# A change to a kernel

A Trainium2 kernel in Tile. Each change is traced through the code before it is run; then its result is given, and at the end why.

## The inputs

From the reference program:

~~~python
D_MODEL = 2048
BATCH = 1
SEQ = 512
DEPTH = 2
D_MIX = D_MODEL
HEAD_DIM = 128
N_HEADS_A = 8
N_HEADS_B = 8
D_A = N_HEADS_A * HEAD_DIM
D_B = N_HEADS_B * HEAD_DIM
IDX_HEADS = 16
IDX_DIM = 64
TOPK_MAX = 256
Q_BLOCK = 128
RET_CHUNK = 128
N_BUCKETS = 32
MAX_EXACT = 16
MAX_DISTANCE = 128
ROPE_BASE = 10000.0
EPS = 1e-6
IN_SIZES = (D_A, HEAD_DIM, HEAD_DIM, D_A, IDX_HEADS * IDX_DIM, IDX_DIM, IDX_HEADS, D_B, D_B, D_B, D_B)
N_IN = 2 * D_A + 2 * HEAD_DIM + IDX_HEADS * IDX_DIM + IDX_DIM + IDX_HEADS + 4 * D_B
kernel_name = "hymba_dsa_retnet_hybrid"
_drawn_inputs = setup_inputs
def setup_inputs(seed: int = 0) -> dict:
    key = jax.random.key(seed)
    ks = jax.random.split(key, 12)
    f32 = jnp.float32
    x = jax.random.normal(ks[0], (BATCH, SEQ, D_MODEL), f32)
    c = jax.random.normal(ks[1], (BATCH, D_MODEL), f32)
    positions = jnp.broadcast_to(jnp.arange(SEQ, dtype=jnp.int32)[None, :], (BATCH, SEQ))
    rel_bias = 0.5 * jax.random.normal(ks[2], (N_BUCKETS, N_HEADS_A), f32)
    norm_gain = 1.0 + 0.05 * jax.random.normal(ks[3], (DEPTH, D_MODEL), f32)
    w_mod = 0.5 * D_MODEL ** -0.5 * jax.random.normal(ks[4], (DEPTH, D_MODEL, 3 * D_MODEL), f32)
    b_mod = 0.02 * jax.random.normal(ks[5], (DEPTH, 3 * D_MODEL), f32)
    w_in = D_MODEL ** -0.5 * jax.random.normal(ks[6], (DEPTH, D_MODEL, N_IN), f32)
    q_norm_gain = 1.0 + 0.05 * jax.random.normal(ks[7], (DEPTH, HEAD_DIM), f32)
    k_norm_gain = 1.0 + 0.05 * jax.random.normal(ks[8], (DEPTH, HEAD_DIM), f32)
    ret_norm_gain = 1.0 + 0.05 * jax.random.normal(ks[9], (DEPTH, D_B), f32)
    w_out = D_MIX ** -0.5 * jax.random.normal(ks[10], (DEPTH, D_MIX, D_MODEL), f32)
    return {"x": x, "c": c, "positions": positions, "rel_bias": rel_bias,
            "norm_gain": norm_gain, "w_mod": w_mod, "b_mod": b_mod, "w_in": w_in,
            "q_norm_gain": q_norm_gain, "k_norm_gain": k_norm_gain,
            "ret_norm_gain": ret_norm_gain, "w_out": w_out}
def setup_inputs(seed=0):
    import zlib
    import numpy as np
    out = dict(_drawn_inputs(seed))
    spreads = {}
    factors = {'rel_bias': 3.762,
     'norm_gain': 2.748,
     'b_mod': 2.718,
     'q_norm_gain': 8.0,
     'k_norm_gain': 8.0,
     'ret_norm_gain': 5.435}
    for name, (base, spread) in spreads.items():
        noise = np.random.default_rng([zlib.crc32(name.encode()), seed]).standard_normal(out[name].shape)
        drawn = base * np.exp(spread * noise) if base else spread * noise
        out[name] = __import__('jax').numpy.asarray(drawn.astype(out[name].dtype))
    for name, factor in factors.items():
        out[name] = (out[name] * factor).astype(out[name].dtype)
    return out
~~~

## The kernel

This version passes the check below.

~~~python
import math
from collections import deque
from contextlib import ExitStack
import numpy as np
import concourse.bass as bass
import concourse.tile as tile
from concourse import mybir
from concourse._compat import with_exitstack
F32 = mybir.dt.float32
F32R = mybir.dt.float32r
BF = mybir.dt.bfloat16
I32 = mybir.dt.int32
AF = mybir.ActivationFunctionType
OP = mybir.AluOpType
PSUM = bass.MemoryType.PSUM
DRAM = bass.MemoryType.DRAM
AX = mybir.AxisListType
P = 128
T = 512
NB = T // P
D = 2048
KT = D // P
DEPTH = 2
HA = 8
HB = 8
N_IN = 7504
QA, KA, VA, GA, QI, KI, WI, QB, KB, VB, GB = (
    0, 1024, 1152, 1280, 2304, 3328, 3392, 3408, 4432, 5456, 6480)
EPS = 1e-6
NEG = -1e30
REPL = -3e38
TOPK = 128
GBUFS = 27
BUD = 4.0
MWBUFS = 6
BUD0 = 3.0
DEBUG = False
C_ID, C_CAUS, C_INV, C_THR, C_BLK, C_ONE, C_END = 0, 128, 256, 257, 258, 262, 390
R_B, R_G, R_RG, R_QG, R_KG, R_C, R_END = 0, 48, 64, 72, 73, 74, 90
def shape_constants():
    cst = np.zeros((P, C_END), np.float32)
    cst[:, C_ID:C_ID + P] = np.eye(P, dtype=np.float32)
    q = np.arange(P)
    cst[:, C_CAUS:C_CAUS + P] = np.where(q[None, :] <= q[:, None], 0.0, NEG)
    half = 64
    inv = np.power(10000.0, -np.arange(half, dtype=np.float64) / half).astype(np.float32)
    cst[:, C_INV] = np.concatenate([inv, inv])
    thr = [-3e38] + [float(r) for r in range(1, 17)]
    for k in range(1, 16):
        thr.append(float(math.ceil(16.0 * 2.0 ** (3.0 * k / 16.0) - 1e-9)))
    cst[:, C_THR] = np.tile((np.array(thr, np.float64) - 0.5).astype(np.float32), 4)
    for t in range(4):
        cst[32 * t:32 * t + 32, C_BLK + t] = 1.0
    cst[:, C_ONE:C_ONE + P] = 1.0
    dec = np.zeros((HB, P, T), np.float32)
    f = np.arange(T)[None, :] - np.arange(P)[:, None]
    for h in range(HB):
        lg = math.log1p(-2.0 ** (-5.0 - h))
        dec[h] = np.where(f >= 0, np.exp(lg * np.maximum(f, 0)) * P ** -0.5, 0.0)
    dec = np.concatenate([dec, dec[:, :, :256], np.zeros((HB, P, P), np.float32), dec[:, :, :P]], axis=2)
    return cst, dec
class Group:
    def __init__(self, W, cols, kper, kind, nt, act, evac, pool="pj", pre=None, post=None, name="", kr=(0, KT)):
        self.W, self.cols, self.kper, self.kind, self.nt = W, cols, kper, kind, nt
        self.act, self.evac, self.pool, self.pre, self.post, self.name = act, evac, pool, pre, post, name
        self.N = sum(w for _, w in cols)
        self.k0, self.k1 = kr
        self.nch = (self.k1 - self.k0) // kper
        self.ps = None
@with_exitstack
def hybrid_trunk(ctx, tc, x, c, positions, rel_bias, norm_gain, w_mod, b_mod, w_in,
                 q_norm_gain, k_norm_gain, ret_norm_gain, w_out, cst_d, dec_d, out):
    nc = tc.nc
    arena = ctx.enter_context(tc.tile_pool(name="arena", bufs=1))
    ring = ctx.enter_context(tc.tile_pool(name="ring", bufs=3))
    gen = ctx.enter_context(tc.tile_pool(name="gen", bufs=GBUFS))
    small = ctx.enter_context(tc.tile_pool(name="small", bufs=1))
    psum = ctx.enter_context(tc.tile_pool(name="psum", bufs=4, space=PSUM))
    dram = ctx.enter_context(tc.tile_pool(name="dram", bufs=1, space=DRAM))
    ctx.enter_context(tc.manual_schedule(engines={mybir.EngineType.Pool}))
    mm = nc.tensor.matmul
    act = nc.scalar.activation
    stt = nc.vector.scalar_tensor_tensor
    tt = nc.vector.tensor_tensor
    ts = nc.vector.tensor_scalar
    dma = nc.sync.dma_start
    def G(name, dt=F32):
        return gen.tile([P, T], dt, name=name, tag="g")
    def MW():
        return gen.tile([P, T], F32, name="mw", tag="mw", bufs=MWBUFS)
    def PX(name):
        return psum.tile([P, T], F32, name=name, tag="px")
    def A(i, name, dt=F32):
        return arena.tile([P, T], dt, name=name, tag=f"A{i}")
    def sm(name, n, tag=None, bufs=1, dt=F32):
        return small.tile([P, n], dt, name=name, tag=tag or name, bufs=bufs)
    def f(a):
        return a.bitcast(F32)
    def transposed(o, i, idn):
        nc.tensor.transpose(o, i, idn)
    cst = sm("cst", C_END)
    dma(cst, cst_d)
    ident = cst[:, C_ID:C_ID + P]
    caus = cst[:, C_CAUS:C_CAUS + P]
    ones = cst[:, C_ONE:C_ONE + P]
    eps = sm("eps", 1)
    nc.vector.memset(eps, EPS)
    zero = sm("zero", P)
    nc.vector.memset(zero, 0.0)
    xs_d = [dram.tile([KT, P, T], F32, name=f"xs{l}") for l in range(DEPTH)]
    bias_d = dram.tile([NB, P, HA, T], F32, name="bias_d")
    parT = []
    for l in range(DEPTH):
        rows = G("rows")
        dma(rows[R_B:R_G, :P], b_mod[l].rearrange("(a b) -> a b", b=P))
        dma(rows[R_G:R_RG, :P], norm_gain[l].rearrange("(a b) -> a b", b=P))
        dma(rows[R_RG:R_QG, :P], ret_norm_gain[l].rearrange("(a b) -> a b", b=P))
        dma(rows[R_QG:R_KG, :P], q_norm_gain[l:l + 1])
        dma(rows[R_KG:R_C, :P], k_norm_gain[l:l + 1])
        dma(rows[R_C:R_END, :P], c[0].rearrange("(a b) -> a b", b=P))
        ps = PX("pp")
        transposed(ps[:, :R_END], rows[:R_END, :P], ident[:R_END, :R_END])
        pt = sm(f"parT{l}", R_END)
        nc.vector.tensor_copy(pt, ps[:, :R_END])
        parT.append(pt)
    cs = sm("cs", KT)
    act(cs, parT[0][:, R_C:R_END], AF.Silu)
    gqk = []
    for l in range(DEPTH):
        g = sm(f"gqk{l}", 1)
        ts(g, parT[l][:, R_QG:R_KG], parT[l][:, R_KG:R_C], P ** -0.5, op0=OP.mult, op1=OP.mult)
        gqk.append(g)
    shiftT = [sm(f"shift{l}", KT) for l in range(DEPTH)]
    AT = [sm(f"A{l}", KT) for l in range(DEPTH)]
    gateT = [sm(f"gate{l}", KT) for l in range(DEPTH)]
    tasks = deque()
    flags = set()
    def spawn(g):
        tasks.append(g)
    def fill(budget):
        spent = 0.0
        for g in list(tasks):
            if spent >= budget:
                break
            while True:
                r = next(g, None)
                if r is None:
                    tasks.remove(g)
                    break
                cost, again = r
                spent += cost
                if not again or spent >= budget:
                    break
    def need(flag):
        n = 0
        while flag not in flags:
            n += 1
            assert n < 10000 and tasks, flag
            fill(1e9)
        if n:
            print("drained for", flag, n)
    stream = []
    wf, whl = {}, {}
    st = {"dma": 0, "split": 0, "i": 0}
    def load_chunk(i):
        g, ch = stream[i]
        t = ring.tile([P, 1024], F32, name="wf", tag="wf")
        v = t[:, :g.kper * g.N].rearrange("p (k n) -> p k n", n=g.N)
        o = 0
        for c0, w in g.cols:
            src = g.W[(g.k0 + ch * g.kper) * P:(g.k0 + (ch + 1) * g.kper) * P, c0:c0 + w]
            dma(v[:, :, o:o + w], src.rearrange("(k p) n -> p k n", p=P))
            o += w
        wf[i] = t
    def split_chunk(i):
        g, ch = stream[i]
        n = g.kper * g.N
        t = wf.pop(i)
        h = ring.tile([P, 1024], F32R, name="wh", tag="wh")
        lo = ring.tile([P, 1024], F32R, name="wl", tag="wl")
        act(h[:, :n], t[:, :n], AF.Copy)
        tt(lo[:, :n], t[:, :n], f(h[:, :n]), op=OP.subtract)
        whl[i] = (h, lo)
    def ahead(nd, ns):
        while st["dma"] < min(nd, len(stream)):
            load_chunk(st["dma"])
            st["dma"] += 1
        while st["split"] < min(ns, len(stream)):
            split_chunk(st["split"])
            st["split"] += 1
    def step(budget=3.0, modn=2):
        i = st["i"]
        st["i"] += 1
        g, ch = stream[i]
        first, last = ch == 0, ch == g.nch - 1
        ahead(i + 5, i + 3)
        if g.pre:
            g.pre(ch)
        for _ in range(modn):
            next(modgen, None)
        if not last:
            fill(budget)
        if first:
            g.ps = [psum.tile([P, T], F32, name=f"pj{n}", tag=g.pool) for n in range(g.nt)]
        wh, wl = whl.pop(i)
        for n in range(g.nt):
            for kk in range(g.kper):
                k = g.k0 + ch * g.kper + kk
                ah, al = g.act(k)
                s0, s1 = k == g.k0, k == g.k1 - 1
                if g.kind == "t":
                    o = kk * g.N + n * P
                    mm(g.ps[n], wh[:, o:o + P], ah, start=s0, stop=False)
                    mm(g.ps[n], wh[:, o:o + P], al, start=False, stop=False)
                    mm(g.ps[n], wl[:, o:o + P], ah, start=False, stop=s1)
                else:
                    q = g.ps[n][:, :g.N]
                    o = kk * g.N
                    mm(q, ah[:, n * P:(n + 1) * P], wh[:, o:o + g.N], start=s0, stop=False)
                    mm(q, ah[:, n * P:(n + 1) * P], wl[:, o:o + g.N], start=False, stop=False)
                    mm(q, al[:, n * P:(n + 1) * P], wh[:, o:o + g.N], start=False, stop=s1)
            if last:
                g.evac(n, g.ps[n])
        if g.post:
            g.post(ch)
        if last:
            g.ps = None
            fill(budget)
            if DEBUG:
                print(i, g.name, [t.__name__ for t in tasks])
    def mod_finish(l, acc, dsts):
        ps = PX("pm")
        for j in range(4):
            mm(ps[:, j:j + 1], acc[:, j * P:(j + 1) * P], ones[:, :1], start=True, stop=True)
        for kind, col, j in dsts:
            n = 1 if len(dsts) == 4 else 4
            if kind == 0:
                tt(shiftT[l][:, col:col + n], ps[:, j:j + n], parT[l][:, R_B + col:R_B + col + n], op=OP.add)
            elif kind == 1:
                t = sm("mt", 4, bufs=2)
                tt(t[:, :n], ps[:, j:j + n], parT[l][:, R_B + KT + col:R_B + KT + col + n], op=OP.add)
                stt(AT[l][:, col:col + n], t[:, :n], 1.0, parT[l][:, R_G + col:R_G + col + n],
                    op0=OP.add, op1=OP.mult)
            else:
                tt(gateT[l][:, col:col + n], ps[:, j:j + n],
                   parT[l][:, R_B + 2 * KT + col:R_B + 2 * KT + col + n], op=OP.add)
    def mod_add(acc, w, rt):
        if rt == 0:
            ts(acc, w, cs[:, 0:1], None, op0=OP.mult)
        else:
            stt(acc, w, cs[:, rt:rt + 1], acc, op0=OP.mult, op1=OP.add)
    mod0 = {}
    def mod0_load(p, rt):
        w = MW()
        r = w_mod[0][rt * P:(rt + 1) * P, :]
        src = r[:, :2 * D].rearrange("p (s n) -> p s n", s=2)[:, :, 256 * p:256 * p + 256]
        dma(w.rearrange("p (s n) -> p s n", s=2), src)
        return w
    def mod0_run(p, r0, r1):
        if r0 == 0:
            mod0[p] = G("macc")
        for rt in range(r0, r1):
            mod_add(mod0[p], mod0_load(p, rt), rt)
    def mod0_end(p):
        mod_finish(0, mod0.pop(p), [(0, 2 * p, 0), (0, 2 * p + 1, 1), (1, 2 * p, 2), (1, 2 * p + 1, 3)])
    def mod_rest():
        blocks = [(0, b) for b in range(8, 12)] + [(1, b) for b in (0, 4, 1, 5, 2, 6, 3, 7, 8, 9, 10, 11)]
        seq = [(l, b, rt) for l, b in blocks for rt in range(KT)]
        tiles = {}
        AHEAD = 4
        def load(j):
            if j < len(seq):
                l, b, rt = seq[j]
                tiles[j] = MW()
                dma(tiles[j], w_mod[l][rt * P:(rt + 1) * P, 512 * b:512 * b + 512])
        for j in range(AHEAD):
            load(j)
        pend = None
        for j, (l, b, rt) in enumerate(seq):
            load(j + AHEAD)
            if rt == 0:
                acc = G("macc")
            mod_add(acc, tiles.pop(j), rt)
            if pend and rt == 3:
                mod_finish(*pend)
                pend = None
            if rt == KT - 1:
                pend = (l, acc, [(b // 4, 4 * (b % 4), 0)])
                flags.add(("mod", l, b // 4, b % 4))
            yield
        mod_finish(*pend)
        yield
    modgen = iter(())
    Hh, Hl = {}, {}
    def make_h(l, k, xt, rstd):
        u = G("u")
        stt(u, xt, AT[l][:, k:k + 1], rstd, op0=OP.mult, op1=OP.mult)
        hh = arena.tile([P, T], F32R, name="hh", tag=f"H{k}")
        hl = arena.tile([P, T], F32R, name="hl", tag=f"L{k}")
        act(hh, u, AF.Identity, bias=shiftT[l][:, k:k + 1])
        stt(hl, u, shiftT[l][:, k:k + 1], f(hh), op0=OP.add, op1=OP.subtract)
        Hh[k], Hl[k] = hh, hl
    def put_y(k, yt):
        hh = arena.tile([P, T], F32R, name="yh", tag=f"H{k}")
        hl = arena.tile([P, T], F32R, name="yl", tag=f"L{k}")
        act(hh, yt, AF.Copy)
        tt(hl, yt, f(hh), op=OP.subtract)
        Hh[k], Hl[k] = hh, hl
    def hact(k):
        return Hh[k], Hl[k]
    def make_rstd(ssq):
        ps = PX("prs")
        for j in range(NB):
            mm(ps[:, j:j + 1], ssq[:, j * P:(j + 1) * P], ones[:, :1], start=True, stop=True)
        r = sm("rcol", NB)
        act(r, ps[:, :NB], AF.Sqrt, bias=eps, scale=1.0 / D)
        nc.vector.reciprocal(r, r)
        pb = PX("prb")
        for j in range(NB):
            mm(pb[:, j * P:(j + 1) * P], r[:, j:j + 1].to_broadcast([P, P]), ident, start=True, stop=True)
        return pb
    def add_sq(ssq, xt, k):
        if k == 0:
            act(ssq, xt, AF.Square)
        else:
            q = G("sq")
            act(q, xt, AF.Square)
            tt(ssq, ssq, q, op=OP.add)
    X = {}
    state = {}
    def start_x():
        xt_in = {}
        for q in range(4):
            for j in range(NB):
                t = G("xin")
                dma(t, x[j * P:(j + 1) * P, q * T:(q + 1) * T])
                xt_in[j, q] = t
        ssq = G("ssq")
        for k in range(KT):
            ps = PX("pxt")
            q, o = divmod(k, 4)
            for j in range(NB):
                transposed(ps[:, j * P:(j + 1) * P], xt_in[j, q][:, o * P:(o + 1) * P], ident)
            X[k] = A(k, "xT")
            act(X[k], ps, AF.Copy)
            add_sq(ssq, X[k], k)
            dma(xs_d[0][k], X[k])
        state["rstd"] = make_rstd(ssq)
    def make_h0(k):
        hv = G("hv")
        hh = arena.tile([P, T], F32R, name="hh", tag=f"H{k}")
        hl = arena.tile([P, T], F32R, name="hl", tag=f"L{k}")
        act(hh, X[k], AF.Identity, bias=shiftT[0][:, k:k + 1], scale=AT[0][:, k:k + 1])
        act(hv, X[k], AF.Identity, bias=shiftT[0][:, k:k + 1], scale=AT[0][:, k:k + 1])
        tt(hl, hv, f(hh), op=OP.subtract)
        Hh[k], Hl[k] = hh, hl
    def pre_l0(ch):
        if ch < 7:
            mod0_run(ch + 1, 0, KT // 2)
        mod0_end(ch)
        for k in (2 * ch, 2 * ch + 1):
            tt(X[k], X[k], state["rstd"], op=OP.mult)
            make_h0(k)
        if ch < 7:
            mod0_run(ch + 1, KT // 2, KT)
        if ch == 7:
            X.clear()
    def pre_l1(ch):
        if ch == 0:
            make_h(1, 0, X[0], state["rstd"])
            make_h(1, 1, X[1], state["rstd"])
        if ch < 7:
            for k in (2 * ch + 2, 2 * ch + 3):
                make_h(1, k, X[k], state["rstd"])
        if ch == 7:
            X.clear()
    tab = {}
    def rot_tables():
        pi_ = G("posi", I32)
        dma(pi_, bass.AP(tensor=positions.tensor, offset=positions.offset, ap=[[0, P], [1, T]]))
        pos = G("pos")
        nc.vector.tensor_copy(pos, pi_)
        tab["pos"] = pos
        flags.add("pos")
        yield 0.6, False
        ang, n, r = G("ang"), G("nn"), G("rr")
        ts(ang, pos, cst[:, C_INV:C_INV + 1], None, op0=OP.mult)
        magic = 12582912.0
        ts(n, ang, 1.0 / (2 * math.pi), magic, op0=OP.mult, op1=OP.add)
        ts(n, n, magic, None, op0=OP.subtract)
        c1 = 6.28125
        c2 = float(np.float32(2 * math.pi - c1))
        c2 = float(np.frombuffer((np.frombuffer(np.float32(c2).tobytes(), np.uint32) & np.uint32(0xFFFFF000)).tobytes(), np.float32)[0])
        c3 = 2 * math.pi - c1 - c2
        stt(r, n, -c1, ang, op0=OP.mult, op1=OP.add)
        yield 2.0, False
        stt(r, n, -c2, r, op0=OP.mult, op1=OP.add)
        stt(r, n, -c3, r, op0=OP.mult, op1=OP.add)
        lim = 3.1415925
        ts(ang, r, lim, -lim, op0=OP.min, op1=OP.max)
        sin = sm("sin", T)
        cos = sm("cos", T)
        act(sin[0:64], ang[0:64], AF.Sin, scale=-1.0)
        act(sin[64:128], ang[64:128], AF.Sin)
        yield 1.5, False
        ts(r, r, math.pi / 2, None, op0=OP.add)
        ts(n, r, math.pi, -2 * math.pi, op0=OP.is_gt, op1=OP.mult)
        tt(r, r, n, op=OP.add)
        ts(r, r, lim, -lim, op0=OP.min, op1=OP.max)
        act(cos, r, AF.Sin)
        tab["sin"], tab["cos"] = sin, cos
        flags.add("rot")
        yield 1.8, False
    def bias_tables():
        rb = sm("rb", 2 * HA)
        nc.vector.memset(rb[:, HA:], 0.0)
        for tl in range(4):
            dma(rb[32 * tl:32 * tl + 32, :HA], rel_bias)
            dma(rb[32 * tl + 1:32 * tl + 32, HA:], rel_bias[:31])
        top = sm("top", 1)
        dma(top, bass.AP(tensor=rel_bias.tensor, offset=rel_bias.offset + 31 * HA, ap=[[0, 16], [1, HA], [1, 1]]))
        ts(top, top, 0.5, None, op0=OP.mult)
        pos = tab["pos"]
        pt = sm("pt", P)
        p4 = pos.rearrange("p (m l) -> p l m", l=4)
        for tl in range(4):
            ts(pt[32 * tl:32 * tl + 32, :], p4[32 * tl:32 * tl + 32, tl, :],
               cst[32 * tl:32 * tl + 32, C_THR:C_THR + 1], None, op0=OP.subtract)
        bd = sm("bd", 32)
        tt(rb[:, :HA], rb[:, :HA], rb[:, HA:], op=OP.subtract)
        for tl in range(4):
            ts(bd[:, tl * HA:(tl + 1) * HA], rb[:, :HA], cst[:, C_BLK + tl:C_BLK + tl + 1], 0.5,
               op0=OP.mult, op1=OP.mult)
        parts = []
        for i in range(3):
            b = sm(f"bd{i}", 32, dt=BF)
            nc.vector.tensor_copy(b, bd)
            if i < 2:
                tt(bd, bd, b, op=OP.subtract)
            parts.append(b)
        yield 1.5, False
        def indicators(j, q):
            w = P * (j + 1)
            ind = []
            for i in range(2):
                t = gen.tile([P, 2 * T], BF, name="ind", tag="g")
                for u in range(2):
                    col = 32 * j + 4 * q + 2 * i + u
                    v = t[:, u * T:u * T + w]
                    act(v, pos[:, :w], AF.Sign, bias=pt[:, col:col + 1], scale=-1.0)
                    ind.append(v)
            return ind
        for j in range(NB):
            w = P * (j + 1)
            for q in range(8):
                ind = indicators(j, q)
                ps = PX("pb")
                for i in range(3):
                    for tau in range(4):
                        mm(ps[32 * tau:32 * tau + 32, :w], parts[i], ind[tau],
                           start=i == 0, stop=i == 2, tile_position=(0, 32 * tau))
                bt = G("bt")
                ts(bt[:, :w], ps[:, :w], top, None, op0=OP.add)
                dma(bias_d[j].rearrange("(q r) h s -> q (r h) s", q=8)[q][:, :w], bt[:, :w])
                yield 0.0, False
        flags.add("bias")
    def layer(l):
        W_in, W_out = w_in[l], w_out[l]
        first = l == 0
        L = {}
        def evac_s(j, ps):
            if j == 0:
                L["VH"], L["VL"] = G("vah", F32R), G("val", F32R)
                L["KT"], L["KI2"] = G("ktok"), G("ki2")
                L["WI"] = sm("wi", NB * 16, bufs=1)
                L["ssk"] = sm("ssk", NB)
            s = slice(j * P, (j + 1) * P)
            act(L["KT"][:, s], ps[:, 0:P], AF.Copy)
            act(L["VH"][:, s], ps[:, P:2 * P], AF.Copy)
            nc.vector.tensor_copy(L["KI2"][:, j * P:j * P + 64], ps[:, 256:320])
            tt(L["VL"][:, s], ps[:, P:2 * P], f(L["VH"][:, s]), op=OP.subtract)
            nc.vector.tensor_copy(L["WI"][:, j * 16:(j + 1) * 16], ps[:, 320:336])
            nc.vector.tensor_copy(L["KI2"][:, j * P + 64:(j + 1) * P], L["KI2"][:, j * P:j * P + 64])
            if j == NB - 1:
                spawn(s_task())
        def s_task():
            ki2, kt, ssk = L["KI2"], L["KT"], L["ssk"]
            scr = G("scr")
            for j in range(NB):
                act(scr[:, :P], kt[:, j * P:(j + 1) * P], AF.Square, accum_out=ssk[:, j:j + 1])
            rk = sm("rk", NB)
            act(rk, ssk, AF.Sqrt, bias=eps, scale=1.0 / P)
            nc.vector.reciprocal(rk, rk)
            for j in range(NB):
                ts(kt[:, j * P:(j + 1) * P], kt[:, j * P:(j + 1) * P], rk[:, j:j + 1], None, op0=OP.mult)
            ps = PX("pki")
            for j in range(NB):
                transposed(ps[:, j * P:(j + 1) * P], ki2[:, j * P:(j + 1) * P], ident)
            L["KIH"], L["KIL"] = G("kih", F32R), G("kil", F32R)
            act(L["KIH"], ps, AF.Copy)
            tt(L["KIL"], ps, f(L["KIH"]), op=OP.subtract)
            acc = {}
            for j in range(1, NB):
                a = G("iacc")
                nc.gpsimd.memset(a[:, :j * P], 0.0)
                nc.gpsimd.tensor_copy(a[:, j * P:(j + 1) * P], caus)
                acc[j] = a
            L["acc"] = acc
            flags.add(("ki", l))
            yield 2.5, False
            ps = PX("pka")
            for j in range(NB):
                transposed(ps[:, j * P:(j + 1) * P], kt[:, j * P:(j + 1) * P], ident)
            L["KH"], L["KL"] = G("kh", F32R), G("kl", F32R)
            act(L["KH"], ps, AF.Copy, scale=gqk[l])
            stt(L["KL"], ps, gqk[l], f(L["KH"]), op0=OP.mult, op1=OP.subtract)
            flags.add(("ka", l))
            yield 0.6, False
        SAB = {}
        def evac_qi(base):
            def ev(n, ps):
                nt = base + n
                sa = A(2 * nt, "sa", F32R)
                sb = A(2 * nt + 1, "sb", F32R)
                act(sa[0:64], ps[0:64], AF.Copy)
                act(sb[64:128], ps[64:128], AF.Copy)
                tt(sa[64:128], ps[0:64], f(sa[0:64]), op=OP.subtract)
                tt(sb[0:64], ps[64:128], f(sb[64:128]), op=OP.subtract)
                SAB[nt] = (sa, sb)
                spawn(idx_task(nt))
            return ev
        done_idx = []
        def idx_task(nt):
            while ("ki", l) not in flags:
                yield 0.0, False
            sa, sb = SAB.pop(nt)
            for j in range(1, NB):
                w = P * (j + 1)
                jb = slice(j * P, (j + 1) * P)
                pp = [PX("pdot"), PX("pdot")]
                for hd, s in enumerate((sa, sb)):
                    mm(pp[hd][:, :w], s[:, jb], L["KIH"][:, :w], start=True, stop=False)
                for hd, s in enumerate((sa, sb)):
                    r = slice(64 * hd, 64 * hd + 64)
                    mm(pp[hd][:, :w], s[r, jb], L["KIL"][r, :w], start=False, stop=True)
                a = L["acc"][j]
                for hd in range(2):
                    r = G("relu")
                    act(r[:, :w], pp[hd][:, :w], AF.Relu)
                    c0 = j * 16 + 2 * nt + hd
                    stt(a[:, :w], r[:, :w], L["WI"][:, c0:c0 + 1], a[:, :w], op0=OP.mult, op1=OP.add)
                yield 2 * (w + 66) / 960, False
            done_idx.append(nt)
            if len(done_idx) == 8:
                flags.add(("idx", l))
                spawn(topk_task())
        def topk_task():
            L["mask"] = {0: caus}
            for j in range(1, NB):
                w = P * (j + 1)
                a = L["acc"][j]
                m8 = sm("m8", 8, bufs=2)
                for r in range(TOPK // 8):
                    nc.vector.max(m8, a[:, :w])
                    nc.vector.match_replace(a[:, :w], m8, a[:, :w], REPL)
                    yield 2 * (w + 66) / 960, True
                ts(a[:, :w], a[:, :w], -2e38, NEG, op0=OP.is_ge, op1=OP.mult)
                L["mask"][j] = a
            flags.add(("mask", l))
            yield 0.3, False
        vc = {}
        def evac_vb(half):
            def ev(j, ps):
                m = sm("vm", 4, bufs=2)
                v4 = ps.rearrange("p (h e) -> p h e", e=P)
                nc.vector.tensor_reduce(m, v4, axis=AX.X, op=OP.add)
                ts(m, m, 1.0 / P, None, op0=OP.mult)
                t = G("vc")
                tt(t.rearrange("p (h e) -> p h e", e=P), v4,
                   m.unsqueeze(2).to_broadcast([P, 4, P]), op=OP.subtract)
                vc[half, j] = t
            return ev
        def evac_qk(g):
            got = {}
            def ev(n, ps):
                if n == 0 and first:
                    need("rot")
                if n == 0 and g == 0:
                    need(("idx", l))
                b = A(2 * n, "rb_")
                t = A(8 + 2 * g + n, "ra_") if 2 * g + n < 8 else G("ra_")
                act(b[0:64], ps[64:128], AF.Copy)
                act(b[64:128], ps[0:64], AF.Copy)
                tt(t, ps, tab["cos"], op=OP.mult)
                got[n] = (b, t)
                if n == 3:
                    spawn(rot_task(g, got))
            return ev
        def rot_task(g, got):
            hl = {}
            for n in (0, 2, 1, 3):
                b, t = got.pop(n)
                tt(b, b, tab["sin"], op=OP.mult)
                tt(t, t, b, op=OP.add)
                hi = A(2 * n, "rh", F32R)
                lo = A(2 * n + 1, "rl", F32R)
                act(hi, t, AF.Copy)
                tt(lo, t, f(hi), op=OP.subtract)
                hl[n] = (hi, lo)
                if n == 2:
                    spawn(ret_task(2 * g, hl[0], hl[2]))
                if n == 3:
                    spawn(ret_task(2 * g + 1, hl[1], hl[3]))
                yield 1.8, n in (0, 1)
        def ret_task(h, q, k):
            (qh, ql), (kh, kl) = q, k
            while h > 0 and ("sc", l, h - 1) not in flags:
                yield 0.0, False
            dk, dk2 = G("dec"), G("dec2")
            dma(dk, dec_d[h][:, :T])
            dma(dk2, dec_d[h][:, T:])
            vh, vl = G("vh", F32R), G("vl", F32R)
            o = (h % 4) * P
            for j in range(NB):
                v = vc[h // 4, j][:, o:o + P]
                act(vh[:, j * P:(j + 1) * P], v, AF.Copy)
                tt(vl[:, j * P:(j + 1) * P], v, f(vh[:, j * P:(j + 1) * P]), op=OP.subtract)
            yield 0.8, True
            S = {}
            def scores(ps, o, j, c0):
                n = T - c0
                kb = slice(j * P, (j + 1) * P)
                dst = ps[:, o:o + n]
                mm(dst, kh[:, kb], qh[:, c0:], start=True, stop=False)
                mm(dst, kh[:, kb], ql[:, c0:], start=False, stop=False)
                mm(dst, kl[:, kb], qh[:, c0:], start=False, stop=True)
            def split(ps, d, width):
                s, sh, sl = G("s"), G("sh", F32R), G("sl", F32R)
                tt(s[:, :width], ps[:, :width], d[:, :width], op=OP.mult)
                act(sh[:, :width], s[:, :width], AF.Copy)
                tt(sl[:, :width], s[:, :width], f(sh[:, :width]), op=OP.subtract)
                return sh, sl
            ps = PX("psc")
            scores(ps, 0, 0, 0)
            a = split(ps, dk, T)
            S[0] = (a, 0)
            ps = PX("psc")
            scores(ps, 0, 1, P)
            a = split(ps, dk, 384)
            S[1] = (a, 0)
            yield 2.2, False
            ps = PX("psc")
            scores(ps, 0, 2, 2 * P)
            scores(ps, 256, 3, 2 * P)
            a = split(ps, dk2, T)
            S[2], S[3] = (a, 0), (a, 256)
            flags.add(("sc", l, h))
            yield 1.1, False
            ps = PX("pret")
            for j in range(NB):
                (sh, sl), o = S[j]
                n = max(T - j * P, 256)
                vb = slice(j * P, (j + 1) * P)
                dst = ps[:, T - n:]
                mm(dst, vh[:, vb], sh[:, o:o + n], start=j == 0, stop=False)
                mm(dst, vh[:, vb], sl[:, o:o + n], start=False, stop=False)
                mm(dst, vl[:, vb], sh[:, o:o + n], start=False, stop=j == NB - 1)
            sq = G("rsq")
            act(sq, ps, AF.Square)
            y = A(8 + h, "ret")
            act(y, ps, AF.Copy)
            yield 0.1, False
            ps = PX("pvar")
            mm(ps, ones, sq, start=True, stop=True)
            act(sq, ps, AF.Sqrt, bias=eps, scale=1.0 / P)
            r = G("rinv")
            nc.vector.reciprocal(r, sq)
            yield 4.3, False
            stt(y, y, parT[l][:, R_RG + h:R_RG + h + 1], r, op0=OP.mult, op1=OP.mult)
            Y[8 + h] = y
            flags.add(("ret", l, h))
            yield 0.6, False
        Y = {}
        def evac_qa(g):
            got = {}
            def ev(n, ps):
                h = 4 * g + n
                if n == 0:
                    need(("sc", l, HB - 1))
                qh = A(h, "qh", F32R)
                ql = A(4 + n, "ql", F32R) if g == 0 else G("ql", F32R)
                sq = G("qsq")
                act(qh, ps, AF.Copy)
                act(sq, ps, AF.Square)
                tt(ql, ps, f(qh), op=OP.subtract)
                got[n] = (qh, ql, sq)
                if n == 3:
                    spawn(rq_task(g, got))
            return ev
        def rq_task(g, got):
            while ("mask", l) not in flags or "bias" not in flags:
                yield 0.0, False
            ps = PX("prq")
            for n in range(4):
                sq = got[n][2]
                for j in range(NB):
                    mm(ps[:, 4 * n + j:4 * n + j + 1], sq[:, j * P:(j + 1) * P], ones[:, :1],
                       start=True, stop=True)
            rq = sm("rq", 16, bufs=2)
            act(rq, ps[:, :16], AF.Sqrt, bias=eps, scale=1.0 / P)
            nc.vector.reciprocal(rq, rq)
            for n in range(4):
                spawn(att_task(4 * g + n, got[n][0], got[n][1], rq[:, 4 * n:4 * n + 4]))
            got.clear()
            yield 0.2, False
        def att_task(h, qh, ql, rq):
            bt = {}
            for key, js in (("a", (0, 1)), ("b", (2,)), ("c", (3,))):
                t = G("bias")
                o = 0
                for j in js:
                    w = P * (j + 1)
                    dma(t[:, o:o + w], bias_d[j][:, h, :w])
                    bt[j] = (t, o)
                    o += w
            yield 0.0, False
            while h > 0 and ("att1", l, h - 1) not in flags:
                yield 0.0, False
            Lt = {}
            def logits(ps, o, j):
                w = max(P * (j + 1), 256)
                qb = slice(j * P, (j + 1) * P)
                dst = ps[:, o:o + w]
                mm(dst, qh[:, qb], L["KH"][:, :w], start=True, stop=False)
                mm(dst, qh[:, qb], L["KL"][:, :w], start=False, stop=False)
                mm(dst, ql[:, qb], L["KH"][:, :w], start=False, stop=True)
            def soft(j, ps, o):
                t, bo = bt[j]
                w = P * (j + 1)
                v = t[:, bo:bo + w]
                mx, su = sm("mx", 1, bufs=6), sm("su", 1, bufs=6)
                stt(v, ps[:, o:o + w], rq[:, j:j + 1], v, op0=OP.mult, op1=OP.add)
                nc.vector.tensor_tensor_reduce(v, v, L["mask"][j][:, :w], scale=1.0, scalar=-3e38,
                                               op0=OP.add, op1=OP.max, accum_out=mx)
                ts(mx, mx, -1.0, None, op0=OP.mult)
                act(v, v, AF.Exp, bias=mx, accum_out=su)
                nc.vector.reciprocal(su, su)
                Lt[j] = (v, su)
            ps = PX("plg")
            logits(ps, 0, 0)
            logits(ps, 256, 1)
            ps2 = PX("plg")
            logits(ps2, 0, 2)
            soft(0, ps, 0)
            soft(1, ps, 256)
            soft(2, ps2, 0)
            yield 2.5, False
            ps = PX("plg")
            logits(ps, 0, 3)
            soft(3, ps, 0)
            flags.add(("att1", l, h))
            for j in range(NB):
                v, su = Lt[j]
                ts(v, v, su, None, op0=OP.mult)
            yield 2.2, False
            PT = {}
            for grp in ((0,), (1,), (2, 3)):
                ps = PX("ptr")
                hi, lo = G("pth", F32R), G("ptl", F32R)
                o = 0
                for kt_ in grp:
                    PT[kt_] = (hi, lo, o)
                    if kt_ == NB - 1:
                        o += P
                    for j in range(kt_, NB):
                        transposed(ps[:, o:o + P], Lt[j][0][:, kt_ * P:(kt_ + 1) * P], ident)
                        o += P
                for a, b in ((0, o),) if grp[0] < 2 else ((0, 256), (384, T)):
                    act(hi[:, a:b], ps[:, a:b], AF.Copy)
                    tt(lo[:, a:b], ps[:, a:b], f(hi[:, a:b]), op=OP.subtract)
                if grp[0] == 2:
                    act(hi[:, 256:384], zero, AF.Copy)
                    act(lo[:, 256:384], zero, AF.Copy)
            yield 1.6, False
            ps = PX("patt")
            for j in range(NB):
                hi, lo, o = PT[j]
                n = max(T - j * P, 256)
                vb = slice(j * P, (j + 1) * P)
                dst = ps[:, T - n:]
                mm(dst, L["VH"][:, vb], hi[:, o:o + n], start=j == 0, stop=False)
                mm(dst, L["VH"][:, vb], lo[:, o:o + n], start=False, stop=False)
                mm(dst, L["VL"][:, vb], hi[:, o:o + n], start=False, stop=j == NB - 1)
            y = A(h, "att")
            act(y, ps, AF.Copy)
            Y[h] = y
            flags.add(("att", l, h))
            yield 0.0, False
        def evac_g(base):
            def ev(n, ps):
                k = base + n
                need(("att", l, k) if k < 8 else ("ret", l, k - 8))
                s = G("silu")
                act(s, ps, AF.Silu)
                tt(Y[k], Y[k], s, op=OP.mult)
            return ev
        def post_last(ch):
            for k in (2 * ch, 2 * ch + 1) if ch < 6 else (12, 13, 14, 15) if ch == 7 else ():
                put_y(k, Y.pop(k))
        xr = {}
        ss = {}
        def pre_out(g):
            def pre(ch):
                if ch == 0:
                    for n in range(4):
                        t = G("xr")
                        dma(t, xs_d[l][4 * g + n])
                        xr[4 * g + n] = t
            return pre
        def evac_out(g):
            def ev(n, ps):
                k = 4 * g + n
                t = A(k, "xn") if first else G("xo")
                stt(t, ps, gateT[l][:, k:k + 1], xr.pop(k), op0=OP.mult, op1=OP.add)
                if first:
                    X[k] = t
                    if k == 0:
                        ss["t"] = G("ssq")
                    add_sq(ss["t"], t, k)
                    dma(xs_d[1][k], t)
                    if k == KT - 1:
                        state["rstd"] = make_rstd(ss["t"])
                else:
                    spawn(fin_task(k, t))
            return ev
        def fin_task(k, t):
            yield 0.0, False
            ps = PX("pfin")
            for j in range(NB):
                transposed(ps[:, j * P:(j + 1) * P], t[:, j * P:(j + 1) * P], ident)
            o = G("fin")
            act(o, ps, AF.Copy)
            dma(out.rearrange("(j p) d -> p j d", p=P)[:, :, k * P:(k + 1) * P],
                o.rearrange("p (j e) -> p j e", e=P))
            yield 0.0, False
        gs = []
        S = Group(W_in, [(KA, 256), (KI, 80)], 2, "tok", 4, hact, evac_s, pre=pre_l0 if first else pre_l1, name="S")
        part = {}
        def keep(key):
            def ev(n, ps):
                t = G("part")
                act(t, ps, AF.Copy)
                part[key, n] = t
            return ev
        def joined(keys, evac, base=0):
            def ev(n, ps):
                t = G("join")
                tt(t, ps, part.pop(keys[n]), op=OP.add)
                evac(base + n, t)
            return ev
        lo, hi = (0, KT // 2), (KT // 2, KT)
        if first:
            B1 = Group(W_in, [(QI, 384)], 2, "t", 3, hact, keep("B1"), pool="px", name="B1", kr=lo)
            B2 = Group(W_in, [(QI + 384, 384)], 2, "t", 3, hact, keep("B2"), pool="px", name="B2", kr=lo)
            B3 = Group(W_in, [(QI + 768, 256)], 4, "t", 2, hact, keep("B3"), pool="px", name="B3", kr=lo)
            B4 = Group(W_in, [(QB, 128), (KB, 128)], 4, "t", 2, hact, keep("B4"), pool="px", name="B4", kr=lo)
            B5 = Group(W_in, [(QB + 128, 128), (KB + 128, 128)], 4, "t", 2, hact, keep("B5"), pool="px",
                       name="B5", kr=lo)
            order = [(S, 0), (B1, 0), (S, 1), (B1, 1), (S, 2), (B1, 2), (S, 3), (B1, 3), (B2, 0), (B2, 1), (S, 4),
                     (B2, 2), (B2, 3), (S, 5), (B3, 0), (B3, 1), (S, 6), (B4, 0), (B4, 1), (S, 7), (B5, 0), (B5, 1)]
            gs += order
            seq = [Group(W_in, [(QI, 384)], 2, "t", 3, hact,
                         joined([("B1", 0), ("B1", 1), ("B1", 2)], evac_qi(0)), name="Q3", kr=hi),
                   Group(W_in, [(QI + 384, 384)], 2, "t", 3, hact,
                         joined([("B2", 0), ("B2", 1), ("B2", 2)], evac_qi(3)), name="Q3", kr=hi),
                   Group(W_in, [(QI + 768, 256)], 4, "t", 2, hact,
                         joined([("B3", 0), ("B3", 1)], evac_qi(6)), name="Q2", kr=hi)]
        else:
            seq = [S] + [Group(W_in, [(QI + 512 * g, 512)], 2, "t", 4, hact, evac_qi(4 * g), name="QI")
                         for g in range(2)]
        seq += [Group(W_in, [(VB + 512 * g, 512)], 2, "tok", 4, hact, evac_vb(g), name="VB") for g in range(2)]
        for g in range(4):
            cols = [(QB + 256 * g, 256), (KB + 256 * g, 256)]
            if first and g == 0:
                keys = [("B4", 0), ("B5", 0), ("B4", 1), ("B5", 1)]
                seq.append(Group(W_in, cols, 2, "t", 4, hact, joined(keys, evac_qk(g)), name="QK", kr=hi))
            else:
                seq.append(Group(W_in, cols, 2, "t", 4, hact, evac_qk(g), name="QK"))
        seq += [Group(W_in, [(QA + 512 * g, 512)], 2, "t", 4, hact, evac_qa(g), name="QA") for g in range(2)]
        seq += [Group(W_in, [(GA + 512 * g, 512)], 2, "t", 4, hact, evac_g(4 * g), name="GA") for g in range(2)]
        seq += [Group(W_in, [(GB + 512 * g, 512)], 2, "t", 4, hact, evac_g(8 + 4 * g),
                      post=post_last if g == 1 else None, name="GB") for g in range(2)]
        seq += [Group(W_out, [(512 * g, 512)], 2, "t", 4, hact, evac_out(g), pre=pre_out(g), name="OUT")
                for g in range(4)]
        for g in seq:
            gs += [(g, ch) for ch in range(g.nch)]
        return gs
    start_x()
    mod0_run(0, 0, KT)
    spawn(rot_tables())
    spawn(bias_tables())
    NS = 22
    n0 = None
    for l in range(DEPTH):
        gs = layer(l)
        stream.extend(gs)
        if l == 0:
            n0 = len(gs)
    for i in range(len(stream)):
        if i < NS:
            step(BUD0, 0)
            if i == NS - 1:
                modgen = mod_rest()
        else:
            step(BUD, (2 if i < n0 else 1))
    while tasks:
        fill(1e9)
_INS = ["x", "c", "positions", "rel_bias", "norm_gain", "w_mod", "b_mod", "w_in",
        "q_norm_gain", "k_norm_gain", "ret_norm_gain", "w_out"]
def kernel(**inputs):
    import concourse.bacc as _bacc
    from concourse.bass_utils import run_bass_kernel_spmd as _run
    nc = _bacc.Bacc("TRN2", target_bir_lowering=False, num_devices=1)
    arrays, args = {}, []
    host = {n: np.ascontiguousarray(inputs[n]) for n in _INS}
    host["x"] = host["x"].reshape(T, D)
    host["positions"] = host["positions"].reshape(T)
    host["const"], host["decay"] = shape_constants()
    for name in _INS + ["const", "decay"]:
        a = host[name]
        arrays[f"in_{name}_dram"] = a
        args.append(nc.dram_tensor(f"in_{name}_dram", a.shape, mybir.dt.from_np(a.dtype),
                                   kind="ExternalInput").ap())
    args.append(nc.dram_tensor("out_0_dram", (T, D), F32, kind="ExternalOutput").ap())
    with tile.TileContext(nc) as tc:
        hybrid_trunk(tc, *args)
    r = _run(nc, [arrays], core_ids=[0])
    return r.results[0]["out_0_dram"].reshape(1, T, D)
~~~

## The check

Each version is built for the chip and then run in the instruction-level simulator with its race detector on. The run must end, and the outputs must be finite and agree with the reference within bounds. A version can fail by a data race, a semaphore race, a deadlock, NaN or inf, wrong values, a read of memory that it has not written, or a refusal by the build. The simulator fills memory that was never written with NaN and refuses most reads of bytes that still belong to an earlier tile. Tile gives a tile its slot at its first write; tiles of one tag take their slots in the order in which the code first writes them, while other ready work may be reordered; a deadlock over slots is found when the kernel is built.

## Change 1, to the kernel above

~~~diff
--- before.py
+++ after.py
@@ -30,9 +30,9 @@
 NEG = -1e30
 REPL = -3e38
 TOPK = 128
-GBUFS = 27
+GBUFS = 23
 BUD = 4.0
-MWBUFS = 6
+MWBUFS = 10
 BUD0 = 3.0
 DEBUG = False
 C_ID, C_CAUS, C_INV, C_THR, C_BLK, C_ONE, C_END = 0, 128, 256, 257, 258, 262, 390
~~~

### Trace

1. Hunk: `GBUFS = 27` becomes 23, so tag "g" of pool `gen` (default `bufs=GBUFS`) has 23 slots. `MWBUFS = 6` becomes 10, so tag "mw" has 10 slots. No shape, PSUM tag or index changes.

2. Space. Each slot of both tags is [128, 512] fp32, 2048 bytes per partition; "ind" is [P, 2*T] BF, also 2048. Before: 27 + 6 = 33 slots. After: 23 + 10 = 33 slots, 67,584 bytes. The sum is unchanged, so space closes.

3. Tag "mw". `mod_rest` keeps `AHEAD = 4` loads plus the tile in use, 5 live. `mod0_run` holds one tile at a time. Ten slots only let DMAs run further ahead; a read still depends on its own tile's DMA. Nothing fails here.

4. Tag "g" at the start. `start_x` writes 16 "xin", then "ssq" and "sq": 18 live, under 23. The "rows" tiles have been transposed out before. Closed.

5. Does tag "g" fit during the first 22 steps? Indices in `order`: (S,7) is step 19, (B5,0) is 20, (B5,1) is 21. B1, B2, B3 and B4 end at steps 7, 12, 15 and 18, each `keep` writing one "part" per n: 3 + 3 + 2 + 2 = 10. These are read only by `part.pop(keys[n])` in `joined`, at step 25 or later.

6. Task position. Each step makes one `fill`. `rot_tables` ends after four fills, leaving "pos". `bias_tables` yields once, then 32 times, one yield per visit. It sits near the head of the queue and is visited each time. Fill 1 takes the preamble, so the fill of step i produces item i of 1..32. At step 22 it is still producing "ind" tiles, and they read `pos`.

7. Step 19. `pre_l0(7)` consumes the last layer-0 "macc" of `mod0`. `evac_s` writes "vah", "val", "ktok", "ki2" and spawns `s_task`. Its fill costs 0 for bias, then runs the first part of `s_task`: "scr", "kih", "kil", three "iacc". "scr" and "ki2" end there. Held: pos 1, parts 10, vah/val 2, ktok 1, kih/kil 2, iacc 3 = 19.

8. Step 20. Bias takes two "ind" (21) and gives them back after "bt". Then the second part of `s_task` writes "kh" and "kl" after `ktok` was transposed: 19 - 1 + 2 = 20 held.

9. Step 21. `keep("B5")` writes two parts: 22 held. The fill then wants two "ind" tiles, 24 in all. Could the first "ind" be freed before the second is written? Its matmuls for tau 0 and 1 might be moved ahead of those for tau 2 and 3, so this step alone is not decisive.

10. Step 22. `modgen` is now `mod_rest()`, and `modn=2` runs before the fill, so `acc = G("macc")` is written: 23 held. The fill then writes another "ind", the 24th. The reads that could free a slot are:
 - pos: this and later `act(v, pos...)` calls.
 - 12 parts: each is freed by a `tt` that writes a "join" tile, same tag and later in order.
 - vah, val, kh, kl, three iacc: attention or masks, much later.
 - kih, kil: `idx_task`, after `evac_qi`, which needs a "join".
 - macc: `mod_finish` reads it through `PX("pm")`, a "px" tile first written after this fill's "pb", whose matmuls read the "ind".

11. Could hoisted work break that? Later `mod_add`s on this acc can be moved forward, but they do not release it; `mod_finish` stands behind "pb" in the "px" order. All 23 holders wait on something behind the blocked write, so the cycle closes.

12. Does this counting contradict the passing 27? At step 22 the need is 23 + 2 = 25. At the first join it is 23 + 1 = 24. Both fit 27, so the counts agree with the working version.

13. Remaining places. In the QK stage vah, val, kh, kl and three iacc (7), eight "vc", one or two "macc" and a `ret_task` peak near 10 would also exceed 23. That lies later and adds nothing to the ranking.

14. Forecast: the certain fault is slot exhaustion of tag "g" at step 22, or already at 21. No data race or stale read comes earlier, because a tile simply waits for its slot. The build should find the deadlock over slots.

Verdict before the run: it deadlocks (chance of passing: 3 in 100).

### Result

The version deadlocked.

~~~text
DeadlockException: Deadlock detected!
Tile mw_2385 (needed by I-2386, InstDMACopy from kernel.py::275) is waiting for a slot of tag 'mw' (without tag= or offset=, a tile's tag is its name) of pool 'gen' (bufs=10); all of that tag's slots are held by mw_2217, mw_2219, mw_2221, mw_2223, mw_2225, mw_2229, mw_2281, mw_2284, mw_2333, mw_2336.
Tile ind_2192 (needed by I-2193, InstActivation from kernel.py::450) is waiting for a slot of tag 'g' of pool 'gen' (bufs=23); all of that tag's slots are held by iacc_2083, iacc_2086, iacc_2089, ind_2189, kh_2125, kih_2079, kil_2080, kl_2126, part_1109, part_1117, part_1125, part_1432, part_1440, part_1448, part_1675, part_1689, part_1915, part_1929, part_2173, part_2187, pos_489, vah_1992, val_1993.
Tile wh_2584 (needed by I-2586, InstActivation from kernel.py::181) is waiting for a slot of tag 'wh' (without tag= or offset=, a tile's tag is its name) of pool 'ring' (bufs=3); all of that tag's slots are held by wh_2329, wh_2381, wh_2493.
Tile pj1_2562 (needed by I-2570, InstMatmult from kernel.py::213) is waiting for a slot of tag 'pj' of pool 'psum' (bufs=4); all of that tag's slots are held by pj0_2254, pj0_2561, pj1_2255, pj2_2256.
Tile wf_2670 (needed by I-2671, InstDMACopy from kernel.py::172) is waiting for a slot of tag 'wf' (without tag= or offset=, a tile's tag is its name) of pool 'ring' (bufs=3); all of that tag's slots are held by wf_2379, wf_2491, wf_2582.
If the tiles on a line above must be live at the same time, raise bufs= for their tag or give some of them another tag.
  line 935, in kernel: with tile.TileContext(nc) as tc:
~~~

## Trying a fix

Step 9 found this fault: `ind_2192` is the second indicator tile, the 24th "g" tile. The 23 slots hold `ind_2189`, twelve parts, three iacc, kh, kl, kih, kil, vah, val and pos. `GBUFS = 23` is the fault; restoring 27 needs 8192 bytes, which shorter "wh" and "wl" rings supply.

~~~diff
--- before.py
+++ after.py
@@ -31,5 +31,5 @@
 REPL = -3e38
 TOPK = 128
-GBUFS = 23
+GBUFS = 27
 BUD = 4.0
 MWBUFS = 10
@@ -177,6 +177,6 @@
         n = g.kper * g.N
         t = wf.pop(i)
-        h = ring.tile([P, 1024], F32R, name="wh", tag="wh")
-        lo = ring.tile([P, 1024], F32R, name="wl", tag="wl")
+        h = ring.tile([P, 1024], F32R, name="wh", tag="wh", bufs=2)
+        lo = ring.tile([P, 1024], F32R, name="wl", tag="wl", bufs=2)
         act(h[:, :n], t[:, :n], AF.Copy)
         tt(lo[:, :n], t[:, :n], f(h[:, :n]), op=OP.subtract)
@@ -194,5 +194,5 @@
         g, ch = stream[i]
         first, last = ch == 0, ch == g.nch - 1
-        ahead(i + 5, i + 3)
+        ahead(i + 4, i + 2)
         if g.pre:
             g.pre(ch)
~~~

Tag "g" regains its passing count and "mw" keeps ten. Four more gen slots cost 8192 bytes; one "wh" and one "wl" slot give back 4096 each, so the total is unchanged. At step i, split i + 1 needs the slot of i - 1, whose matmuls are already written, and load i + 3 needs the slot of i, already split. The remaining risk is that less split-ahead tightens some slot order elsewhere; that weighs little. Chance of passing: 91 in 100.

The patched version passed the check.

The run confirms that 27 "g" slots beside ten "mw" slots build and pass in the simulator; the patched version was not run on a chip. The patch cures the fault. It gives up one chunk of loading ahead and one of splitting ahead. The argument that load i + 3 takes the slot of a chunk already split does not hold at step 0: there `ahead` writes load 3 before split 0. That load only waits, since split 0 does not depend on it. Neither the shorter rings nor the smaller `ahead` was tested alone, nor was 27 shown to be the least count. The crowded QK stage needed no mend of its own.

## Why change 1 failed

The deciding rule comes from the code and the message: a tag whose live tiles exceed `bufs`, with every release that could free a slot depending on the blocked write or on something behind it, deadlocks. Equal total space does not help, because a free "mw" slot cannot hold a "g" tile. Before the change, 27 slots left three spare at this point. The loop `for i in range(3)` outside `for tau in range(4)` makes the two indicator tiles live together; that matmul order kept the first from being freed is likely, but the message does not say so.

On a chip. The build stops while the instructions are being ordered, so no program exists and nothing reaches a chip.

The trace in hindsight. The forecast was right. Steps 7 to 9 decided it with their count of 22 held tiles and two "ind" tiles more.

Step 9 is false in "this step alone is not decisive": the build stopped there. Steps 10 and 11 are false for this build in "23 held" with the macc among them: no macc is in the list, and the 23rd holder is the first "ind" of step 21. Step 14 names 22 first and keeps 21 as an alternative; 21 is the fact.

The result settles the doubt about hoisting the matmuls. Step 13 rests on an estimate and was not run at 23 slots; the patched version, with 27, does not deadlock there.

To carry over. When a change moves slots from one tag to another at equal total space, count the live tiles of the reduced tag at its fullest point, including long-held partial results and every tile that interleaved matmuls need at once.
